# A change to a kernel

A Trainium2 kernel in Tile for eight cores. Each change is traced through the code before it is run; then its result is given, and at the end why.

## The reference

~~~python
import jax, jax.numpy as jnp
from jax import lax
import numpy as np
D_MODEL = 2048
BATCH = 1
SEQ = 256
DEPTH = 2
N_MIXERS = 2
GLA_HEADS = 4
GLA_DK = D_MODEL // 2
GLA_DV = D_MODEL
GLA_DK_HEAD = GLA_DK // GLA_HEADS
GLA_DV_HEAD = GLA_DV // GLA_HEADS
GLA_RANK = 16
GLA_TAU = 16.0
GLA_CHUNK = 64
FOX_HEADS = 16
FOX_HEAD_DIM = D_MODEL // FOX_HEADS
FOX_Q_BLOCK = 128
D_FF = 5632
CONV_WIDTH = 3
NORM_EPS = 1e-6
MOD_SCALE = 0.1
kernel_name = "hybrid_gla_fox_convffn_adaln"
def rmsnorm(x, gain):
    xf = x.astype(jnp.float32)
    xf = xf * lax.rsqrt(jnp.mean(xf * xf, axis=-1, keepdims=True) + NORM_EPS)
    return xf.astype(x.dtype) * gain
def gla_mixer(h, w_in, w_gate, b_gate, g_norm, w_out):
    bsz, seq, _ = h.shape
    n_chunks = seq // GLA_CHUNK
    proj = h @ w_in
    q, k, v, r, a = jnp.split(
        proj, [GLA_DK, 2 * GLA_DK, 2 * GLA_DK + GLA_DV, 2 * GLA_DK + 2 * GLA_DV], axis=-1)
    log_alpha = jax.nn.log_sigmoid((a @ w_gate + b_gate).astype(jnp.float32)) / GLA_TAU
    def chunks(t):
        return t.astype(jnp.float32).reshape(
            bsz, n_chunks, GLA_CHUNK, GLA_HEADS, -1).transpose(0, 3, 1, 2, 4)
    q = chunks(q) * (GLA_DK_HEAD ** -0.5)
    k = chunks(k)
    v = chunks(v)
    b = jnp.cumsum(chunks(log_alpha), axis=3)
    q_dec = q * jnp.exp(b)
    k_inv = k * jnp.exp(-b)
    causal = jnp.tril(jnp.ones((GLA_CHUNK, GLA_CHUNK), dtype=bool))
    attn = jnp.where(causal, jnp.einsum('bhnck,bhnsk->bhncs', q_dec, k_inv), 0.0)
    o_intra = jnp.einsum('bhncs,bhnsv->bhncv', attn, v)
    b_last = b[:, :, :, -1:, :]
    k_end = k * jnp.exp(b_last - b)
    chunk_decay = jnp.exp(b_last[:, :, :, 0, :])
    def step(state, xs):
        qd, kd, vv, dec = xs
        o = jnp.einsum('bhck,bhkv->bhcv', qd, state)
        state = dec[..., None] * state + jnp.einsum('bhck,bhcv->bhkv', kd, vv)
        return state, o
    state0 = jnp.zeros((bsz, GLA_HEADS, GLA_DK_HEAD, GLA_DV_HEAD), jnp.float32)
    xs = tuple(jnp.moveaxis(t, 2, 0) for t in (q_dec, k_end, v, chunk_decay))
    _, o_inter = lax.scan(step, state0, xs)
    o = o_intra + jnp.moveaxis(o_inter, 0, 2)
    o = o.transpose(0, 2, 3, 1, 4).reshape(bsz, seq, GLA_HEADS, GLA_DV_HEAD)
    o = rmsnorm(o, g_norm.reshape(GLA_HEADS, GLA_DV_HEAD).astype(jnp.float32))
    o = o.reshape(bsz, seq, GLA_DV).astype(h.dtype) * jax.nn.silu(r)
    return o @ w_out
def fox_mixer(h, w_in, b_f, q_gain, k_gain, w_out):
    bsz, seq, _ = h.shape
    proj = h @ w_in
    q, k, v, og, fl = jnp.split(proj, [D_MODEL, 2 * D_MODEL, 3 * D_MODEL, 4 * D_MODEL], axis=-1)
    q = rmsnorm(q.reshape(bsz, seq, FOX_HEADS, FOX_HEAD_DIM), q_gain) * (FOX_HEAD_DIM ** -0.5)
    k = rmsnorm(k.reshape(bsz, seq, FOX_HEADS, FOX_HEAD_DIM), k_gain)
    v = v.reshape(bsz, seq, FOX_HEADS, FOX_HEAD_DIM)
    q, k, v = (t.transpose(0, 2, 1, 3) for t in (q, k, v))
    log_f = jax.nn.log_sigmoid((fl + b_f).astype(jnp.float32))
    cum = jnp.cumsum(log_f, axis=1).transpose(0, 2, 1)
    n_blocks = seq // FOX_Q_BLOCK
    q_blocks = q.reshape(bsz, FOX_HEADS, n_blocks, FOX_Q_BLOCK, FOX_HEAD_DIM).transpose(2, 0, 1, 3, 4)
    cum_blocks = cum.reshape(bsz, FOX_HEADS, n_blocks, FOX_Q_BLOCK).transpose(2, 0, 1, 3)
    key_pos = jnp.arange(seq)
    def attend(args):
        qb, cb, blk = args
        q_pos = blk * FOX_Q_BLOCK + jnp.arange(FOX_Q_BLOCK)
        logits = (jnp.einsum('bhqd,bhkd->bhqk', qb, k).astype(jnp.float32)
                  + cb[..., None] - cum[:, :, None, :])
        logits = jnp.where(key_pos[None, :] <= q_pos[:, None], logits, -jnp.inf)
        p = jax.nn.softmax(logits, axis=-1)
        return jnp.einsum('bhqk,bhkd->bhqd', p.astype(v.dtype), v)
    o = lax.map(attend, (q_blocks, cum_blocks, jnp.arange(n_blocks)))
    o = o.transpose(1, 0, 3, 2, 4).reshape(bsz, seq, D_MODEL)
    o = o * jax.nn.sigmoid(og)
    return o @ w_out
def conv_ffn(h, w_up, conv_w, conv_b, w_down):
    u = h @ w_up
    u = lax.conv_general_dilated(
        u, conv_w[:, None, :].astype(u.dtype), window_strides=(1,),
        padding=[(CONV_WIDTH - 1, 0)], dimension_numbers=('NWC', 'WIO', 'NWC'),
        feature_group_count=2 * D_FF) + conv_b
    gate, val = jnp.split(u, 2, axis=-1)
    return (jax.nn.silu(gate) * val) @ w_down
def setup_float32(seed: int = 0) -> dict:
    key = jax.random.key(0)
    ks = jax.random.split(key, 24)
    n_gla = (DEPTH + 1) // 2
    n_fox = DEPTH // 2
    f32 = jnp.float32
    def w(k, shape, fan_in, scale=1.0):
        return (scale * fan_in ** -0.5) * jax.random.normal(k, shape, f32)
    def gain(k, shape):
        return 1.0 + 0.05 * jax.random.normal(k, shape, f32)
    gla_in = 2 * GLA_DK + 2 * GLA_DV + GLA_RANK
    fox_in = 4 * D_MODEL + FOX_HEADS
    return {
        "x": jax.random.normal(ks[0], (BATCH, SEQ, D_MODEL), f32),
        "c": jax.random.normal(ks[1], (BATCH, D_MODEL), f32),
        "w_mod": w(ks[2], (DEPTH, D_MODEL, 6 * D_MODEL), D_MODEL, MOD_SCALE),
        "b_mod": 0.02 * jax.random.normal(ks[3], (DEPTH, 6 * D_MODEL), f32),
        "norm_mix": gain(ks[4], (DEPTH, D_MODEL)),
        "norm_ffn": gain(ks[5], (DEPTH, D_MODEL)),
        "gla_w_in": w(ks[6], (n_gla, D_MODEL, gla_in), D_MODEL),
        "gla_w_gate": w(ks[7], (n_gla, GLA_RANK, GLA_DK), GLA_RANK),
        "gla_b_gate": 0.1 * jax.random.normal(ks[8], (n_gla, GLA_DK), f32),
        "gla_norm": gain(ks[9], (n_gla, GLA_DV)),
        "gla_w_out": w(ks[10], (n_gla, GLA_DV, D_MODEL), GLA_DV),
        "fox_w_in": w(ks[11], (n_fox, D_MODEL, fox_in), D_MODEL),
        "fox_b_f": 3.0 + 0.5 * jax.random.normal(ks[12], (n_fox, FOX_HEADS), f32),
        "fox_q_norm": gain(ks[13], (n_fox, FOX_HEAD_DIM)),
        "fox_k_norm": gain(ks[14], (n_fox, FOX_HEAD_DIM)),
        "fox_w_out": w(ks[15], (n_fox, D_MODEL, D_MODEL), D_MODEL),
        "ffn_w_up": w(ks[16], (DEPTH, D_MODEL, 2 * D_FF), D_MODEL),
        "ffn_conv_w": w(ks[17], (DEPTH, CONV_WIDTH, 2 * D_FF), CONV_WIDTH),
        "ffn_conv_b": 0.02 * jax.random.normal(ks[18], (DEPTH, 2 * D_FF), f32),
        "ffn_w_down": w(ks[19], (DEPTH, D_FF, D_MODEL), D_FF),
        "norm_final": gain(ks[20], (D_MODEL,)),
    }
def reference_float32(x, c, w_mod, b_mod, norm_mix, norm_ffn,
              gla_w_in, gla_w_gate, gla_b_gate, gla_norm, gla_w_out,
              fox_w_in, fox_b_f, fox_q_norm, fox_k_norm, fox_w_out,
              ffn_w_up, ffn_conv_w, ffn_conv_b, ffn_w_down, norm_final):
    cond = jax.nn.silu(c)
    for i in range(DEPTH):
        mod = (cond @ w_mod[i] + b_mod[i])[:, None, :]
        sh_m, sc_m, g_m, sh_f, sc_f, g_f = jnp.split(mod, 6, axis=-1)
        h = rmsnorm(x, norm_mix[i]) * (1.0 + sc_m) + sh_m
        j = i // N_MIXERS
        if i % N_MIXERS == 0:
            y = gla_mixer(h, gla_w_in[j], gla_w_gate[j], gla_b_gate[j], gla_norm[j], gla_w_out[j])
        else:
            y = fox_mixer(h, fox_w_in[j], fox_b_f[j], fox_q_norm[j], fox_k_norm[j], fox_w_out[j])
        x = x + (1.0 + g_m) * y
        h = rmsnorm(x, norm_ffn[i]) * (1.0 + sc_f) + sh_f
        x = x + (1.0 + g_f) * conv_ffn(h, ffn_w_up[i], ffn_conv_w[i], ffn_conv_b[i], ffn_w_down[i])
    return rmsnorm(x, norm_final)
_drawn_inputs = setup_float32
def setup_float32(seed=0):
    import zlib
    import numpy as np
    out = dict(_drawn_inputs(seed))
    spreads = {}
    factors = {'fox_q_norm': 8.0, 'fox_k_norm': 8.0, 'ffn_conv_b': 3.043}
    for name, (base, spread) in spreads.items():
        noise = np.random.default_rng([zlib.crc32(name.encode()), seed]).standard_normal(out[name].shape)
        drawn = base * np.exp(spread * noise) if base else spread * noise
        out[name] = __import__('jax').numpy.asarray(drawn.astype(out[name].dtype))
    for name, factor in factors.items():
        out[name] = (out[name] * factor).astype(out[name].dtype)
    return out
def setup_inputs():
    return {k: jnp.asarray(v).astype(jnp.bfloat16) for k, v in setup_float32(0).items()}
def reference(**inputs):
    out = reference_float32(**{k: v.astype(jnp.float32) for k, v in inputs.items()})
    return jax.tree.map(lambda v: v.astype(jnp.bfloat16), out)
~~~

## The kernel

This version passes the check below. Parts that the changes do not touch are left out, as marked.

~~~python
import numpy as np
import ml_dtypes
from concourse import mybir, bass
F32 = mybir.dt.float32
BF = mybir.dt.bfloat16
AF = mybir.ActivationFunctionType
OP = mybir.AluOpType
ALL8 = ("core_a", "core_b", "hbm")
HEAD4 = ("core_a", "core_b")
EPS = 1e-6
GROUPS = [list(range(8))]
T = 128
def input_shard_spec():
    return {
# ... lines 15 to 23 left out
        "fox_b_f": (None, ALL8),
# ... lines 25 to 30 left out
        return self.tile[k]
class Thread:
    def __init__(self, gen, prio):
# ... lines 34 to 40 stand in the diff
        self.wd = []
        self.t = 0.0
        self.ev = {}
        self.free_banks = list(range(self.NB))
        self.pool_free = self.dma_free = 0.0
        self.W, self.slot, self.cnt = {}, {}, {}
    def drive(self, threads):
        while threads:
            best, nxt = None, None
            for th in threads:
                w = th.cond()
                if w is None:
                    continue
                if w <= self.t:
                    if best is None or th.prio < best.prio:
                        best = th
                elif nxt is None or w < nxt:
                    nxt = w
            if best is None:
                if nxt is None:
                    raise RuntimeError("no thread can run")
                self.t = nxt
                continue
            try:
                r = next(best.gen)
            except StopIteration:
                threads.remove(best)
                continue
            best.cond = lambda: 0
            if not isinstance(r, tuple):
                self.t += r
            elif r[0] == "lat":
                best.cond = lambda w=self.t + r[1]: w
            elif r[0] == "until":
                best.cond = lambda w=r[1]: w
            elif r[0] == "ev":
                best.cond = lambda n=r[1]: self.ev.get(n)
            elif r[0] == "pr":
                best.prio = r[1]
            elif r[0] == "bank":
                best.cond = lambda n=r[1]: 0 if len(self.free_banks) >= n else None
    def set(self, name, lat=0):
        self.ev[name] = self.t + lat
    def ps(self, shape, dtype, name, keep=0):
        yield ("bank", 1 + keep)
        b = self.free_banks.pop(0)
        t = self.pp.tile(shape, dtype, tag=f"ps{b}", name=name, bufs=1)
        t_ = PS(t, b)
        return t_
    def rel(self, *tiles):
# ... lines 91 to 96 stand in the diff
                d.ins, self.wd[-self.WINDOW].ins.name,
                mybir.DependencyInfo(mybir.DependencyClass.Sync, mybir.DependencyReason.DATA),
                reason="stream window")
        self.wd.append(d)
# ... lines 101 to 106 stand in the diff
            if i >= n:
                yield ("ev", f"free:{tag}:{i - n}")
            if tag == "dnr":
                t, dst = self.dnr, self.dnr[0:64, :]
            elif tag == "wa":
                t = self.wa
                dst = t[:, :, 0:16] if i == 0 else t[:, :, 0:2]
            else:
                t = self.wp.tile(shape, BF, tag=f"{tag}{i % n}", name=key, bufs=1)
                dst = t[:]
            if tag == "up":
                dst = t[:].rearrange("p k (g c) -> p k g c", g=2)
                for j in range(2):
                    self.wload(dst[:, j], src(j))
            else:
                self.wload(dst, src)
            self.W[key], self.slot[key] = t, f"free:{tag}:{i}"
            size = 2 * 128 * int(np.prod(shape[1:]))
            self.dma_free = max(self.dma_free, self.t + 1400) + size / 330
            self.ev["w:" + key] = self.dma_free + 1500
            yield ("lat", 0)
# ... lines 128 to 130 left out
    def loads(self):
        ins, pid, hid = self.ins, self.pid, self.hid
        def mod(l, i):
            src = ins["w_mod"][l, :, bass.ds(pid * 256 + 2048 * i, 256)].rearrange("(p k) c -> p k c", k=16)
            for h in range(2):
                yield f"m{l}{i}{h}", "w4", [128, 8, 256], src[:, 8 * h:8 * h + 8, :]
        def cols(w, col, name):
            src = w[:, bass.ds(col, 256)].rearrange("(k p) c -> p k c", p=128)
            for h in range(2):
                yield f"{name}{h}", "w4", [128, 8, 256], src[:, 8 * h:8 * h + 8, :]
        def out(w, name):
            for k in range(2):
                yield f"{name}{k}", "w4", [128, 2048], w[128 * k:128 * k + 128, :]
        for l in range(2):
# ... lines 145 to 150 stand in the diff
            else:
                wi = ins["fox_w_in"][0]
                yield "wa1", "wa", [128, 16, 2], wi[:, bass.ds(pid * 2 + 8192, 2)].rearrange("(k p) c -> p k c", p=128)
                base = [pid * 256 + 2048 * i for i in range(4)]
            for i in (3, 2, 0, 1):
                yield from cols(wi, base[i], f"i{l}{i}")
            yield from out(ins["gla_w_out" if l == 0 else "fox_w_out"][0], f"o{l}")
# ... lines 158 to 160 left out
            for c in range(8):
                yield f"u{l}{c}", "up", [128, 2, 1408], lambda j, c=c, l=l: ins["ffn_w_up"][l][
                    256 * c + 128 * j:256 * c + 128 * j + 128, :].rearrange("p (g c) -> p g c", g=2)[
                        :, :, bass.ds(pid * 704, 704)]
            wd = ins["ffn_w_down"][l]
            for k in range(5):
                yield f"d{l}{k}", "w4", [128, 2048], wd[128 * k:128 * k + 128, :]
            yield f"d{l}5", "dnr", [64, 2048], wd[640:704, :]
# ... lines 169 to 175 stand in the diff
        bf = ml_dtypes.bfloat16
        idn = np.eye(128, dtype=np.float32)
# ... lines 178 to 275 stand in the diff
        self.nsr = 0
        self.wa = cp.tile([128, 16, 128], BF, name="wa")
# ... lines 278 to 284 stand in the diff
        self.dnr = cp.tile([128, 2048], BF, name="dnr")
        nc.gpsimd.memset(self.dnr[:], 0.0)
# ... lines 287 to 292 stand in the diff
            return ap[:, 128 * blk:128 * blk + 128]
        if blk < 10:
            o = 704 + 128 * (blk - 5)
            return ap[:, o:o + 128]
        return None
# ... lines 298 to 301 left out
    def mixed(ap):
        return ap.rearrange("p (g c) -> p g c", g=2)[:, :, 640:704]
    def coll(self, dst, src, lat, **kw):
        with self.tc.collective(replica_groups=GROUPS, shared_outs=[dst], sems=1) as cc:
            (recv,) = cc.sems
            inc = cc.remote_dma_broadcast_einops(dst, src, remote_sem=recv, **kw)
            cc.wait_inc(recv, inc, acquire=[dst])
# ... lines 309 to 311 left out
    def mods(self):
        nc = self.nc
        for l in range(2):
# ... lines 315 to 320 stand in the diff
                    for k in range(16):
                        nc.tensor.matmul(p[:, b:b + 1], self.W[keys[k // 8]][:, k % 8, 128 * b:128 * b + 128],
                                         self.cond[:, k:k + 1], start=k == 0, stop=k == 15)
# ... lines 324 to 335 stand in the diff
                self.set(f"mod{l}{i}", 300)
    def rstd(self, X, sq, selm, n):
        nc, ap = self.nc, self.apool
        ps = yield from self.ps([128, T], F32, "pssq")
        for b in range(2):
            nc.tensor.matmul(ps[:], self.onesb[:], sq[:, b, :], start=b == 0, stop=b == 1)
        yield 200
        yield ("lat", 100)
        row = ap.tile([1, T], F32, tag=f"row{X}", name="row", bufs=1)
        nc.vector.tensor_copy(row[:], ps[0:1, :])
        self.rel(ps)
        dst = self.srow[X]
        yield ("lat", 250)
        yield self.coll(dst[0:8, :], row[:], 2800, repeat="R p f -> S (R p) f")
        pb = yield from self.ps([128, T], F32, "pbc")
        nc.tensor.matmul(pb[:], selm[:], dst[:], start=True, stop=True)
# ... lines 352 to 356 left out
        self.rel(pb)
        yield ("lat", 600)
        return rs
    def norm(self, X):
# ... lines 361 to 367 stand in the diff
        nc.vector.tensor_tensor(xn[:], xs[:], rs[:].unsqueeze(1).to_broadcast([128, 2, T]), OP.mult)
        return xn
    def norm_ag(self, X, l, i):
        nc, ap = self.nc, self.apool
        xn = yield from self.norm(X)
        yield ("lat", 300)
        yield ("ev", f"mod{l}{i}")
        yield ("ev", f"mod{l}{i + 1}")
        sh, G = self.mod[l, i], self.mod[l, i + 1]
        if X == 1:
            yield ("ev", f"pay{l}{i}")
# ... lines 379 to 392 left out
    def rs_update(self, X, ysend, l, i):
# ... lines 394 to 398 left out
        ps = yield from self.ps([128, 2, T], F32, "psum_y")
# ... lines 400 to 408 left out
    def proj_out(self, X, lhs, rhs, nk, wkeys):
        nc = self.nc
        ys = self.apool.tile([128, 16, T], BF, tag=f"ysend{X}", name="ysend", bufs=1)
# ... lines 412 to 414 left out
        for g in range(4):
            ps = yield from self.ps([128, 4, T], F32, "pout", 1)
# ... lines 417 to 423 left out
            else:
                nc.vector.tensor_copy(ys[:, 4 * g:4 * g + 4, :], ps[:])
            self.rel(ps)
# ... lines 427 to 431 left out
    def inproj(self, X, l, h):
        nc = self.nc
        yield ("pr", 10 + 4 * l + X)
# ... lines 435 to 449 stand in the diff
            yield 1090
        done(3)
        yield ("ev", f"w:i{l}21")
        pv = yield from self.ps([128, 256], F32, "pv", 2)
        for hh in range(2):
            for k in range(8 * hh, 8 * hh + 8):
                nc.tensor.matmul(pv[:], mv(k), w(2, k), start=k == 0, stop=k == 15)
            yield 1070
        done(2)
        if l == 0:
            v = self.apool.tile([128, 256], BF, tag=f"v{X}", name="v", bufs=1)
        else:
            v = self.vx[X]
        nc.scalar.copy(v[:], pv[:])
        self.rel(pv)
        pqk = yield from self.ps([128, 4, T], F32, "pqk", 2)
        for i in range(4):
            if i % 2 == 0:
                yield ("ev", f"w:i{l}{i // 2}1")
            for k in range(16):
                nc.tensor.matmul(pqk[:, i, :], w(i // 2, k)[:, 128 * (i % 2):128 * (i % 2) + 128], mv(k),
                                 start=k == 0, stop=k == 15)
            yield 1090
# ... lines 473 to 489 stand in the diff
        nc.scalar.activation(er[:], pra[:, 0:2, :], AF.Exp, scale=-1.0)
        yield ("lat", 300)
        pz = yield from self.ps([128, 2, T], F32, "pz")
        for b in range(2):
            nc.tensor.matmul(pz[:, b, :], self.wg[:, 128 * b:128 * b + 128], aT[:], start=True, stop=True)
        yield 200
# ... lines 496 to 502 stand in the diff
        nc.scalar.activation(ab[:], ab[:], AF.Exp, scale=-1.0)
        nc.scalar.activation(ab[:], ab[:], AF.Ln, bias=1.0)
        self.sig_tail(er[:])
        yield ("lat", 900)
        ls, cs = mn, f2("cs")
        nc.vector.tensor_tensor(ls[:], mn[:], ab[:], OP.subtract)
        nc.vector.tensor_tensor_scan(fl(cs), self.scanm[:], fl(ls), 0.0, OP.mult, OP.add)
        c4 = cs[:].rearrange("p b (n c) -> p (b n) c", c=64)
        eb, enb, ed = f2("eb"), f2("enb"), f2("ed")
        nc.vector.tensor_tensor(ed[:].rearrange("p b (n c) -> p (b n) c", c=64),
                                c4[:, :, 63:64].to_broadcast([128, 4, 64]), c4, OP.subtract)
# ... lines 514 to 524 left out
        sr = er
# ... lines 526 to 567 left out
        po = yield from self.ps([128, 2, T], F32, "po")
        for d in range(2):
            last = [(n, kb) for n in range(2) if n in Sb for kb in range(2)]
            nc.tensor.matmul(po[:, d, :], v[:, 128 * d:128 * d + 128], am[:], start=True, stop=False)
            for i, (n, kb) in enumerate(last):
                nc.tensor.matmul(po[:, d, 64 * n:64 * n + 64], Sb[n][:, kb, 128 * d:128 * d + 128],
                                 qd[:, kb, 64 * n:64 * n + 64], start=False, stop=i == len(last) - 1)
        yield 500
        yield ("lat", 100)
        sq = ap.tile([128, 2, T], BF, tag=f"sq{X}", name="sqo", bufs=1)
# ... lines 578 to 584 stand in the diff
        og = b2(f"og{X}")
        nc.vector.tensor_tensor(og[:], o1[:], rs[:].unsqueeze(1).to_broadcast([128, 2, T]), OP.mult)
        self.set(f"mix{l}{X}")
        yield ("lat", 400)
        wo = lambda k, m: self.W[f"o{l}{k}"][:, 128 * m:128 * m + 128]
# ... lines 590 to 610 stand in the diff
                         start=True, stop=True)
        yield 270
        yield ("lat", 400)
        nc.vector.tensor_tensor(mn[:], ab[:], mn[:], OP.subtract)
        init = 0.0 if X == 0 else self.cum[:, T - 1:T]
        nc.vector.tensor_tensor_scan(cum[:], self.onesf[0:2, :], mn[:], init, OP.mult, OP.add)
        self.cum = cum
        ks = slice(T * X, T * X + T)
        nh, nl = self.ncum
        nc.vector.tensor_copy(nh[0:2, ks], cum[:])
        nc.vector.tensor_tensor(nl[0:2, ks], cum[:], nh[0:2, ks], OP.subtract)
        rs = f4("rsk")
        nc.scalar.activation(rs[:], pss[:], AF.Ln, scale=1.0 / 128, bias=self.epst[:, 0:1])
        nc.scalar.activation(rs[:], rs[:], AF.Exp, scale=-0.5)
# ... lines 625 to 631 stand in the diff
        qh, ql = b4("qh")[:, 0:2, :], b4("ql")[:, 0:2, :]
        kh, kl = self.kx
        nc.scalar.copy(qh, qk[:, 0:2, :])
        nc.scalar.copy(kh[:, :, ks], qk[:, 2:4, :])
        nc.vector.tensor_tensor(ql, qk[:, 0:2, :], qh, OP.subtract)
        nc.vector.tensor_tensor(kl[:, :, ks], qk[:, 2:4, :], kh[:, :, ks], OP.subtract)
        yield ("lat", 1300)
        S = T * (X + 1)
        pl = yield from self.ps([128, 2, 256], F32, "plog")
        for hd in range(2):
            o = pl[:, hd, 0:S]
            nc.tensor.matmul(o, qh[:, hd, :], kh[:, hd, 0:S], start=True, stop=False)
            nc.tensor.matmul(o, qh[:, hd, :], kl[:, hd, 0:S], start=False, stop=False)
            nc.tensor.matmul(o, ql[:, hd, :], kh[:, hd, 0:S], start=False, stop=False)
            nc.tensor.matmul(o, self.selh[hd], nh[:, 0:S], start=False, stop=False)
            nc.tensor.matmul(o, self.selh[hd], nl[:, 0:S], start=False, stop=False)
            nc.tensor.matmul(pl[:, hd, S - T:S], self.ident, self.neg, start=False, stop=True)
# ... lines 649 to 651 left out
        nc.scalar.activation(er[:], pra[:, 0:2, :], AF.Exp, scale=-1.0)
        self.rel(pra)
# ... lines 654 to 660 stand in the diff
        self.rel(pl)
# ... lines 662 to 668 stand in the diff
        yield ("lat", 700)
        ppt = yield from self.ps([128, 2, 2, T], BF, "ppt")
        for hd in range(2):
            for sb in range(X + 1):
# ... lines 673 to 679 stand in the diff
        po = yield from self.ps([128, 2, T], F32, "pof")
        for hd in range(2):
            for sb in range(X + 1):
                nc.tensor.matmul(po[:, hd, :], self.vx[sb][:, 128 * hd:128 * hd + 128], pT[:, hd, sb, :],
# ... lines 684 to 687 left out
        nc.vector.tensor_tensor(og[:], po[:], er[:], OP.mult)
        self.rel(po)
        self.set(f"mix{l}{X}")
# ... lines 691 to 693 left out
    def ffn(self, X, l, h):
        nc, ap = self.nc, self.apool
        cw = self.cw[l]
# ... lines 697 to 699 left out
        G = ap.tile([128, 6, T], F32, tag="G", name="G", bufs=1)
        V = ap.tile([128, 6, T], BF, tag="V", name="V", bufs=1)
        E = ap.tile([128, 6, T], F32, tag="E", name="E", bufs=1)
        act = self.act[X]
        def sig(bl, pa=slice(0, 128)):
            nc.scalar.activation(E[pa, bl, :], G[pa, bl, :], AF.Exp, scale=-1.0)
            self.sig_tail(E[pa, bl, :])
        def mul(bl, pa=slice(0, 128)):
# ... lines 708 to 711 left out
        for g in range(4):
            blks = order[3 * g:3 * g + 3]
            ps = yield from self.ps([128, 3, T + 2], F32, "pup", 2)
            for j, blk in enumerate(blks):
                for k in range(16):
                    if g == 0 and j == 0 and k % 2 == 0:
                        if k and k % 4 == 0:
                            yield 280
                        yield ("ev", f"w:u{l}{k // 2}")
                    lhs = self.blkcols(up(k), blk) if blk < 10 else self.um[:, k, :]
                    nc.tensor.matmul(ps[:, j, :], lhs, h[:, k // 2, k % 2, :], start=k == 0, stop=k == 15)
                yield 1110 if (g, j) != (0, 0) else 280
            if g == 0 and X == 0:
                for c in range(8):
                    nc.vector.tensor_copy(self.um[:, 2 * c:2 * c + 2, :].rearrange("p k (g c) -> p k g c", g=2),
# ... lines 727 to 745 stand in the diff
                sig(slice(0, 2))
            elif g == 1:
                mul(slice(0, 2))
                sig(slice(2, 3))
            elif g == 2:
# ... lines 751 to 762 left out
    def final(self, X):
# ... lines 764 to 769 left out
        pt = yield from self.ps([128, 256], BF, "ptf")
# ... lines 771 to 780 left out
    def half(self, X):
        yield ("pr", 1)
        h = yield from self.norm_ag(X, 0, 0)
        for l in range(2):
            ys = yield from (self.gla if l == 0 else self.fox)(X, l, h)
            yield from self.rs_update(X, ys, l, 2)
            h = yield from self.norm_ag(X, l, 3)
            ys = yield from self.ffn(X, l, h)
            yield from self.rs_update(X, ys, l, 5)
            if l == 0:
                h = yield from self.norm_ag(X, 1, 0)
        yield from self.final(X)
    def run(self):
        tc, nc, ins = self.tc, self.nc, self.ins
        with tc.sbuf_pool(name="cp", bufs=1) as cp, tc.sbuf_pool(name="wp", bufs=1) as wp, \
                tc.sbuf_pool(name="hp", bufs=1) as hp, tc.sbuf_pool(name="ap", bufs=1) as apool, \
                tc.psum_pool(name="pp", bufs=1) as pp, tc.manual_schedule():
            self.cp, self.wp, self.hp, self.apool, self.pp = cp, wp, hp, apool, pp
            self.mod = {}
            self.setup(cp, pp)
# ... lines 801 to 809 stand in the diff
~~~

## The check

Each version is built for the chip and then run in the instruction-level simulator with its race detector on. The run must end, and the outputs must be finite and agree with the reference within bounds. A version can fail by a data race, a semaphore race, a deadlock, NaN or inf, wrong values, a read of memory that it has not written, or a refusal by the build. The simulator fills memory that was never written with NaN and refuses most reads of bytes that still belong to an earlier tile. Tile gives a tile its slot at its first write; tiles of one tag take their slots in the order in which the code first writes them, while other ready work may be reordered; a deadlock over slots is found when the kernel is built. The race detector takes semaphore waits and drains, with what follows from them, as order. Queue order serves between TensorE's matmuls and transposes, except in the row-tile case below; on another engine it does not order a compute instruction's write after an earlier compute instruction's read, whatever the distance. It also counts as data races, when nothing orders them, two engines on one PSUM bank and 32-partition quadrant, reads included; two matmuls from different row tiles of one tiling mode into one bank and quadrant; and two Pool instructions in which different Q7 cores both read or both write the same 16 partitions, the cores being counted from each operand's start partition. A wait on an engine's compute instruction covers its earlier compute instructions. Most reads of SBUF or PSUM bytes last written under another tensor's name are refused, padding included.

## Change 1, to the kernel above

~~~diff
--- before.py
+++ after.py
@@ -34,7 +34,7 @@
         self.gen, self.prio, self.cond = gen, prio, lambda: 0
 class K:
     NB = 8
-    WINDOW = 3
+    WINDOW = 4
     NS = {"w4": 16, "up": 8, "dnr": 1, "wa": 1}
     def __init__(self, tc, ins, outs):
         self.tc, self.nc, self.ins, self.out = tc, tc.nc, ins, outs[0]
@@ -91,6 +91,15 @@
         for t in tiles:
             self.free_banks.append(t.bank)
     def wload(self, out, in_):
+        if out.shape[0] == 128 and len(out.shape) == 3 and out.shape[1] == 8:
+            for j in (0, 4):
+                self.wload1(out[:, j:j + 4], in_[:, j:j + 4])
+        elif len(out.shape) == 2 and out.shape[1] == 2048:
+            for j in (0, 1024):
+                self.wload1(out[:, j:j + 1024], in_[:, j:j + 1024])
+        else:
+            self.wload1(out, in_)
+    def wload1(self, out, in_):
         d = self.nc.sync.dma_start(out=out, in_=in_)
         if len(self.wd) >= self.WINDOW:
             self.tc.add_manual_dep(
@@ -101,6 +110,10 @@
         return d
     def loader(self):
         for key, tag, shape, src in self.loads():
+            if tag is None:
+                src()
+                self.set("late", 3000)
+                continue
             i = self.cnt.get(tag, 0)
             self.cnt[tag] = i + 1
             n = self.NS[tag]
@@ -145,6 +158,8 @@
             yield from mod(l, 0)
             yield from mod(l, 1)
             if l == 0:
+                yield None, None, None, self.late_loads
+            if l == 0:
                 wi = ins["gla_w_in"][0]
                 yield "wa0", "wa", [128, 16, 16], wi[:, 6144:6160].rearrange("(k p) c -> p k c", p=128)
                 base = [hid * 256, hid * 256 + 1024, pid * 256 + 2048, pid * 256 + 4096]
@@ -169,7 +184,6 @@
             yield from mod(l, 5)
     def setup(self, cp, pp):
         nc, ins = self.nc, self.ins
-        nc.scalar.preload_act_table_set("natural_log_exp_and_others")
         pid = nc.sync.partition_id()
         self.pid = pid
         self.hid = pid // 2
@@ -178,98 +192,81 @@
         s = np.arange(128)
         neg = np.where(s[None, :] <= s[:, None], 0.0, -1e30).astype(np.float32)
         bd = ((s[:, None] <= s[None, :]) & (s[:, None] // 64 == s[None, :] // 64)).astype(np.float32)
-        scanm = np.ones((128, 256), np.float32)
-        scanm[:, ::64] = 0.0
         sel = np.zeros((128, 256), np.float32)
         sel[0, :128] = 1.0
         sel[1, 128:] = 1.0
         cst = np.concatenate([idn, neg, bd, sel], 1).astype(bf)
+        q = nc.scalar
         cb = cp.tile([128, 640], BF, name="cb")
-        nc.scalar.dma_start(out=cb[:], in_=nc.inline_tensor(cst, name="cst_bf")[:, :])
-        self.ident, self.neg, self.bd = cb[:, 0:128], cb[:, 128:256], cb[:, 256:384]
-        self.selh = [cb[:, 384:512], cb[:, 512:640]]
-        self.scanm = cp.tile([128, 256], F32, name="scanm")
-        nc.vector.memset(self.scanm[:], 1.0)
-        for i in range(4):
-            nc.vector.memset(self.scanm[:, 64 * i:64 * i + 1], 0.0)
-        self.onesb = cp.tile([128, 128], BF, name="onesb")
-        nc.vector.memset(self.onesb[:], 1.0)
-        self.onesf = cp.tile([128, 128], F32, name="onesf")
-        nc.vector.memset(self.onesf[:], 1.0)
+        q.dma_start(out=cb[:], in_=nc.inline_tensor(cst, name="cst_bf")[:, :])
+        ct = cp.tile([128, 16], BF, name="ct")
+        q.dma_start(out=ct[:], in_=ins["c"][0, :].rearrange("(p k) -> p k", p=128))
+        xt = self.apool.tile([128, 2, 256], BF, tag="Sb00", name="xt", bufs=1)
+        q.dma_start(out=xt[:], in_=ins["x"][0].rearrange("(h p) d -> p h d", p=128))
+        R = 14
+        rows = cp.tile([R, 256], BF, name="rows")
+        q.dma_start(out=rows[0:2, :], in_=ins["norm_mix"][:, :])
+        apid = nc.scalar.partition_id()
+        q.dma_start(out=rows[2:14, :],
+                    in_=ins["b_mod"].rearrange("l (i d) -> (l i) d", i=6)[:, bass.ds(apid * 256, 256)])
         tb = np.zeros((8, 128), np.float32)
         for r in range(8):
             for p in range(8):
                 tb[r, p] = float(p // 2 == r // 2)
         tbl = nc.inline_tensor(tb, name="cst_sel")
-        selc = cp.tile([128, 1], F32, name="selc")
-        nc.sync.dma_start(out=selc[:], in_=tbl[bass.ds(pid, 1), :].rearrange("o p -> p o"))
-        self.self_ = cp.tile([128, 128], F32, name="self_")
-        nc.vector.tensor_scalar(self.self_[:], self.onesf[:], selc[:, 0:1], None, OP.mult)
+        nc.scalar.preload_act_table_set("natural_log_exp_and_others")
+        self.ident, self.neg, self.bd = cb[:, 0:128], cb[:, 128:256], cb[:, 256:384]
+        self.selh = [cb[:, 384:512], cb[:, 512:640]]
+        self.onesb = cp.tile([128, 128], BF, name="onesb")
+        nc.vector.memset(self.onesb[:], 1.0)
+        self.onesf = cp.tile([128, 128], F32, name="onesf")
+        nc.vector.memset(self.onesf[:], 1.0)
         self.epst = cp.tile([128, 1], F32, name="epst")
         nc.vector.memset(self.epst[:], EPS)
-        xt = self.apool.tile([128, 2, 256], BF, tag="Sb00", name="xt", bufs=1)
-        nc.sync.dma_start(out=xt[:], in_=ins["x"][0].rearrange("(h p) d -> p h d", p=128))
-        ct = cp.tile([128, 16], BF, name="ct")
-        nc.scalar.dma_start(out=ct[:], in_=ins["c"][0, :].rearrange("(p k) -> p k", p=128))
-        R = 22
-        rows = cp.tile([R, 256], BF, name="rows")
-        nc.vector.memset(rows[:], 0.0)
-        q = nc.scalar
-        q.dma_start(out=rows[0:2, :], in_=ins["norm_mix"][:, :])
-        q.dma_start(out=rows[2:4, :], in_=ins["norm_ffn"][:, :])
-        q.dma_start(out=rows[4:5, :], in_=ins["norm_final"][:].rearrange("(o d) -> o d", o=1))
-        for l in range(2):
-            nc.sync.dma_start(
-                out=rows[5 + 6 * l:11 + 6 * l, :],
-                in_=ins["b_mod"][l, :].rearrange("(i d) -> i d", i=6)[:, bass.ds(pid * 256, 256)])
-        q.dma_start(out=rows[17:18, :], in_=ins["gla_b_gate"][:, :])
-        q.dma_start(out=rows[18:19, :], in_=ins["gla_norm"][:, :])
-        q.dma_start(out=rows[19:20, 0:128], in_=ins["fox_q_norm"][:, :])
-        q.dma_start(out=rows[20:21, 0:128], in_=ins["fox_k_norm"][:, :])
-        q.dma_start(out=rows[21:22, 0:2], in_=ins["fox_b_f"][:, :])
-        crow = []
-        for l in range(2):
-            cr = self.apool.tile([4, 1408], BF, tag=f"ysend{l}", name=f"cr{l}", bufs=1)
-            for hh in range(2):
-                nc.sync.dma_start(out=cr[0:3, 704 * hh:704 * hh + 704],
-                                  in_=ins["ffn_conv_w"][l, :, bass.ds(pid * 704 + 5632 * hh, 704)])
-                nc.sync.dma_start(out=cr[3:4, 704 * hh:704 * hh + 704],
-                                  in_=ins["ffn_conv_b"][l:l + 1, bass.ds(pid * 704 + 5632 * hh, 704)])
-            crow.append(cr)
         e = cp.tile([128, 16], F32, name="ce")
         nc.scalar.activation(e[:], ct[:], AF.Exp, scale=-1.0)
         self.cond = cp.tile([128, 16], BF, name="cond")
         self.sig_tail(e[:])
-        nc.vector.tensor_tensor(self.cond[:], ct[:], e[:], OP.mult)
         self.xs = [cp.tile([128, 2, T], F32, name=f"xs{i}") for i in range(2)]
         for h in range(2):
             pt = pp.tile([128, 2, T], BF, tag=f"ps{h}", name="ptx", bufs=1)
             for b in range(2):
                 nc.tensor.transpose(pt[:, b, :], xt[:, h, 128 * b:128 * b + 128], self.ident)
             nc.vector.tensor_copy(self.xs[h][:], pt[:])
+        nc.vector.tensor_tensor(self.cond[:], ct[:], e[:], OP.mult)
         cols = cp.tile([128, 2, R], F32, name="cols")
         pt = pp.tile([128, 2, R], BF, tag="ps2", name="ptc", bufs=1)
         for b in range(2):
             nc.tensor.transpose(pt[:, b, :], rows[:, 128 * b:128 * b + 128], self.ident[0:R, 0:R])
         nc.vector.tensor_copy(cols[:], pt[:])
-        self.cols = cols
+        self.cols0 = cols
         cols1 = cp.tile([128, 2, R], F32, name="cols1")
         nc.vector.tensor_scalar(cols1[:], cols[:], 1.0, None, OP.add)
         self.cols1 = cols1
-        qg = cp.tile([128, 1], F32, name="qg")
-        nc.vector.tensor_scalar(qg[:], cols[:, 0, 19:20], 128 ** -0.5, None, OP.mult)
-        self.qg = qg
-        self.cw = []
-        for l in range(2):
-            pt = pp.tile([128, 11, 4], BF, tag=f"ps{3 + l}", name="ptw", bufs=1)
-            cm = cp.tile([4, 2, 64], BF, name=f"cm{l}")
-            nc.vector.tensor_copy(cm[:], self.mixed(crow[l][:]))
-            for blk in range(11):
-                src = self.blkcols(crow[l][:], blk) if blk < 10 else cm[:].rearrange("p g c -> p (g c)")
-                nc.tensor.transpose(pt[:, blk, :], src, self.ident[0:4, 0:4])
-            w = cp.tile([128, 11, 4], F32, name=f"cw{l}")
-            nc.vector.tensor_copy(w[:], pt[:])
-            self.cw.append(w)
+        late = cp.tile([8, 256], BF, name="late")
+        nc.vector.memset(late[:], 0.0)
+        def late_loads():
+            q = nc.sync
+            selc = cp.tile([128, 1], F32, name="selc")
+            q.dma_start(out=selc[:], in_=tbl[bass.ds(pid, 1), :].rearrange("o p -> p o"))
+            q.dma_start(out=self.wg[0:16, :], in_=ins["gla_w_gate"][0])
+            q.dma_start(out=late[0:1, :], in_=ins["gla_b_gate"][:, :])
+            q.dma_start(out=late[1:2, :], in_=ins["gla_norm"][:, :])
+            q.dma_start(out=late[2:4, :], in_=ins["norm_ffn"][:, :])
+            q.dma_start(out=late[4:5, :], in_=ins["norm_final"][:].rearrange("(o d) -> o d", o=1))
+            q.dma_start(out=late[5:6, 0:128], in_=ins["fox_q_norm"][:, :])
+            q.dma_start(out=late[6:7, 0:128], in_=ins["fox_k_norm"][:, :])
+            q.dma_start(out=late[7:8, 0:2], in_=ins["fox_b_f"][:, :])
+            crow = []
+            for l in range(2):
+                cr = self.apool.tile([4, 1408], BF, tag=f"ysend{l}", name=f"cr{l}", bufs=1)
+                q.dma_start(out=cr[0:3, :].rearrange("w (g c) -> w g c", g=2),
+                            in_=ins["ffn_conv_w"][l].rearrange("w (g c) -> w g c", g=2)[:, :, bass.ds(pid * 704, 704)])
+                q.dma_start(out=cr[3:4, :].rearrange("w (g c) -> w g c", g=2),
+                            in_=ins["ffn_conv_b"][l:l + 1].rearrange("w (g c) -> w g c", g=2)[:, :, bass.ds(pid * 704, 704)])
+                crow.append(cr)
+            self.late = selc, late, crow
+        self.late_loads = late_loads
         self.srow = [cp.tile([128, T], F32, name=f"srow{i}") for i in range(2)]
         for r_ in self.srow:
             nc.gpsimd.memset(r_[:], 0.0)
@@ -278,7 +275,6 @@
         nc.gpsimd.memset(self.wa[:], 0.0)
         self.wg = cp.tile([128, 256], BF, name="wg")
         nc.gpsimd.memset(self.wg[:], 0.0)
-        q.dma_start(out=self.wg[0:16, :], in_=ins["gla_w_gate"][0])
         self.act = [cp.tile([128, 6, T], BF, name=f"act{i}") for i in range(2)]
         for a in self.act:
             nc.gpsimd.memset(a[:, 5, :], 0.0)
@@ -287,6 +283,40 @@
         self.ncum = [cp.tile([128, 256], BF, name=f"ncum{i}") for i in range(2)]
         for a in self.ncum:
             nc.gpsimd.memset(a[:], 0.0)
+    def late_setup(self):
+        nc, cp = self.nc, self.cp
+        yield ("ev", "late")
+        selc, late, crow = self.late
+        self.scanm = cp.tile([128, 256], F32, name="scanm")
+        nc.vector.memset(self.scanm[:], 1.0)
+        for i in range(4):
+            nc.vector.memset(self.scanm[:, 64 * i:64 * i + 1], 0.0)
+        self.self_ = cp.tile([128, 128], F32, name="self_")
+        nc.vector.tensor_scalar(self.self_[:], self.onesf[:], selc[:, 0:1], None, OP.mult)
+        cols = cp.tile([128, 2, 8], F32, name="cols_late")
+        pt = yield from self.ps([128, 2, 8], BF, "ptl")
+        for b in range(2):
+            nc.tensor.transpose(pt[:, b, :], late[:, 128 * b:128 * b + 128], self.ident[0:8, 0:8])
+        nc.vector.tensor_copy(cols[:], pt[:])
+        self.rel(pt)
+        self.cols = cols
+        qg = cp.tile([128, 1], F32, name="qg")
+        nc.vector.tensor_scalar(qg[:], cols[:, 0, 5:6], 128 ** -0.5, None, OP.mult)
+        self.qg = qg
+        self.cols_bf = cols[:, 0, 7:8]
+        self.cw = []
+        for l in range(2):
+            cm = cp.tile([4, 2, 64], BF, name=f"cm{l}")
+            nc.vector.tensor_copy(cm[:], self.mixed(crow[l][:]))
+            pt = yield from self.ps([128, 11, 4], BF, "ptw")
+            for blk in range(11):
+                src = self.blkcols(crow[l][:], blk) if blk < 10 else cm[:].rearrange("p g c -> p (g c)")
+                nc.tensor.transpose(pt[:, blk, :], src, self.ident[0:4, 0:4])
+            w = cp.tile([128, 11, 4], F32, name=f"cw{l}")
+            nc.vector.tensor_copy(w[:], pt[:])
+            self.rel(pt)
+            self.cw.append(w)
+        self.set("late2")
     @staticmethod
     def blkcols(ap, blk):
         if blk < 5:
@@ -315,6 +345,8 @@
             for i, kind in enumerate(("sh", "scm", "g", "sh", "scf", "g")):
                 p = None
                 keys = [f"m{l}{i}{h}" for h in range(2)]
+                if (l, i) == (0, 2):
+                    yield ("ev", "late2")
                 yield ("ev", "w:" + keys[1])
                 p = yield from self.ps([128, 2], F32, "pmod", 1)
                 for b in range(2):
@@ -324,12 +356,12 @@
                 yield 950
                 self.wfree(*keys)
                 r = self.cp.tile([128, 2], F32, name=f"mod{l}{i}")
-                base = (self.cols if kind == "sh" else self.cols1)[:, :, 5 + 6 * l + i]
+                base = (self.cols0 if kind == "sh" else self.cols1)[:, :, 2 + 6 * l + i]
                 nc.vector.tensor_tensor(r[:], p[:], base, OP.add)
                 if kind.startswith("sc"):
-                    row = l if kind == "scm" else 2 + l
+                    gain = self.cols0[:, :, l] if kind == "scm" else self.cols[:, :, 2 + l]
                     r2 = self.cp.tile([128, 2], F32, name=f"modg{l}{i}")
-                    nc.vector.tensor_tensor(r2[:], r[:], self.cols[:, :, row], OP.mult)
+                    nc.vector.tensor_tensor(r2[:], r[:], gain, OP.mult)
                     r = r2
                 self.rel(p)
                 self.mod[l, i] = r
@@ -361,7 +393,7 @@
         nc, ap = self.nc, self.apool
         xs = self.xs[X]
         sq = ap.tile([128, 2, T], BF, tag=f"sq{X}", name="sq", bufs=1)
-        nc.scalar.activation(sq[:], xs[:], AF.Square)
+        nc.vector.tensor_tensor(sq[:], xs[:], xs[:], OP.mult)
         yield ("lat", 400)
         rs = yield from self.rstd(X, sq, self.onesf, 2048)
         xn = ap.tile([128, 2, T], F32, tag=f"xn{X}", name="xn", bufs=1)
@@ -435,15 +467,16 @@
         mv = lambda k: h[:, k // 2, k % 2, 2:]
         w = lambda i, k: self.W[f"i{l}{i}{k // 8}"][:, k % 8, :]
         done = lambda i: self.wfree(f"i{l}{i}0", f"i{l}{i}1") if X == 1 else None
-        pra = yield from self.ps([128, 3, T], F32, "pra", 2)
+        pa = yield from self.ps([128, T], F32, "pa", 2)
         yield ("ev", f"w:wa{l}")
         for k in range(16):
-            nc.tensor.matmul(pra[:, 2, :], self.W[f"wa{l}"][:, k, :], mv(k), start=k == 0, stop=k == 15)
+            nc.tensor.matmul(pa[:], self.W[f"wa{l}"][:, k, :], mv(k), start=k == 0, stop=k == 15)
         yield 1090
         if X == 1:
             self.wfree(f"wa{l}")
         self.set(f"pa{l}{X}", 100)
         yield ("ev", f"w:i{l}31")
+        pra = yield from self.ps([128, 2, T], F32, "pra", 2)
         for b in range(2):
             for k in range(16):
                 nc.tensor.matmul(pra[:, b, :], w(3, k)[:, 128 * b:128 * b + 128], mv(k), start=k == 0, stop=k == 15)
@@ -473,17 +506,16 @@
             if i % 2:
                 done(i // 2)
         yield ("pr", 1)
-        return pqk, pra, v
-    def gate(self, X, l, pra):
-        nc, ap = self.nc, self.apool
-        yield ("ev", f"pa{l}{X}")
+        return pqk, pra, pa, v
     def gla(self, X, l, h):
         nc, ap = self.nc, self.apool
-        pqk, pra, v = yield from self.inproj(X, l, h)
+        yield ("ev", "late2")
+        pqk, pra, pa, v = yield from self.inproj(X, l, h)
         if X == 1:
             yield ("ev", f"mix{l}0")
         aT = ap.tile([128, T], BF, tag="aT", name="aT", bufs=1)
-        nc.scalar.copy(aT[:], pra[:, 2, :])
+        nc.scalar.copy(aT[:], pa[:])
+        self.rel(pa)
         f2 = lambda n: ap.tile([128, 2, T], F32, tag="f" + n, name=n, bufs=1)
         fl = lambda t: t[:].rearrange("p b t -> p (b t)")
         er = f2("er")
@@ -496,7 +528,7 @@
         yield ("lat", 100)
         ab, mn = f2("ab"), f2("mn")
         for b in range(2):
-            bg = self.cols[:, b, 17:18]
+            bg = self.cols[:, b, 0:1]
             nc.scalar.activation(ab[:, b, :], pz[:, b, :], AF.Abs, bias=bg)
             nc.vector.tensor_scalar(mn[:, b, :], pz[:, b, :], bg, 0.0, OP.add, OP.min)
         self.rel(pz)
@@ -578,7 +610,7 @@
         nc.scalar.activation(sq[:], po[:], AF.Square)
         o1 = er
         for d in range(2):
-            nc.vector.scalar_tensor_tensor(o1[:, d, :], po[:, d, :], self.cols[:, d, 18:19], sr[:, d, :], OP.mult, OP.mult)
+            nc.vector.scalar_tensor_tensor(o1[:, d, :], po[:, d, :], self.cols[:, d, 1:2], sr[:, d, :], OP.mult, OP.mult)
         self.rel(po)
         yield ("lat", 300)
         rs = yield from self.rstd(X, sq, self.self_, 512)
@@ -590,21 +622,23 @@
         return (yield from self.proj_out(X, wo, lambda k: og[:, k, :], 2, [f"o{l}0", f"o{l}1"]))
     def fox(self, X, l, h):
         nc, ap = self.nc, self.apool
-        pqk, pra, v = yield from self.inproj(X, l, h)
+        yield ("ev", "late2")
+        pqk, pra, pa, v = yield from self.inproj(X, l, h)
         if X == 1:
             yield ("ev", f"mix{l}0")
-        pa = pra[:, 2, :]
-        b4 = lambda n: ap.tile([128, 4, T], BF, tag="b" + n, name=n, bufs=1)
-        f4 = lambda n: ap.tile([128, 4, T], F32, tag="f" + n, name=n, bufs=1)
+        share = {"sqk": "fab", "qh": "fmn", "ql": "fcs", "rsk": "S0", "qk": "S1"}
+        b4 = lambda n: ap.tile([128, 4, T], BF, tag=share[n], name=n, bufs=1)
+        f4 = lambda n: ap.tile([128, 4, T], F32, tag=share[n], name=n, bufs=1)
         f1 = lambda n: ap.tile([2, T], F32, tag="f" + n, name=n, bufs=1)
-        ab, mn, cum = f1("fab"), f1("fmn"), f1(f"fcum{X}")
-        bfc = self.cols_bf[0:2, 0:1]
+        ab, mn, cum = f1("lab"), f1("lmn"), f1(f"fcum{X}")
+        bfc = self.cols_bf[0:2]
         sq = b4("sqk")
         nc.scalar.activation(sq[:], pqk[:], AF.Square)
         nc.scalar.activation(ab[:], pa[0:2, :], AF.Abs, bias=bfc)
         nc.vector.tensor_scalar(mn[:], pa[0:2, :], bfc, 0.0, OP.add, OP.min)
         nc.scalar.activation(ab[:], ab[:], AF.Exp, scale=-1.0)
         nc.scalar.activation(ab[:], ab[:], AF.Ln, bias=1.0)
+        self.rel(pa)
         yield ("lat", 500)
         pss = yield from self.ps([128, 4, T], F32, "pss")
         nc.tensor.matmul(pss[:].rearrange("p a t -> p (a t)"), self.onesb[:], sq[:].rearrange("p a t -> p (a t)"),
@@ -625,7 +659,7 @@
         self.rel(pss)
         yield ("lat", 1000)
         qk = f4("qk")
-        for i, g in enumerate((self.qg[:, 0:1], self.cols[:, 0, 20:21])):
+        for i, g in enumerate((self.qg[:, 0:1], self.cols[:, 0, 6:7])):
             nc.vector.scalar_tensor_tensor(qk[:, 2 * i:2 * i + 2, :], pqk[:, 2 * i:2 * i + 2, :], g,
                                            rs[:, 2 * i:2 * i + 2, :], OP.mult, OP.mult)
         self.rel(pqk)
@@ -654,7 +688,7 @@
         nm = ap.tile([128, 2], F32, tag="nm", name="nm", bufs=1)
         nc.vector.tensor_reduce(nm[:], pl[:, :, 0:S], mybir.AxisListType.X, OP.max, negate=True)
         yield ("lat", 500)
-        p = ap.tile([128, 2, 256], F32, tag="frsk", name="p", bufs=1)
+        p = ap.tile([128, 2, 256], F32, tag="S0", name="p", bufs=1)
         sm = ap.tile([128, 2], F32, tag="sm", name="sm", bufs=1)
         for hd in range(2):
             nc.scalar.activation(p[:, hd, 0:S], pl[:, hd, 0:S], AF.Exp, bias=nm[:, hd:hd + 1], accum_out=sm[:, hd:hd + 1])
@@ -662,7 +696,7 @@
         yield ("lat", 700)
         rc = ap.tile([128, 2], F32, tag="rc", name="rc", bufs=1)
         nc.vector.reciprocal(rc[:], sm[:])
-        pn = ap.tile([128, 2, 256], BF, tag="pn", name="pn", bufs=1)
+        pn = ap.tile([128, 2, 256], BF, tag="feb", name="pn", bufs=1)
         for hd in range(2):
             nc.vector.tensor_scalar(pn[:, hd, 0:S], p[:, hd, 0:S], rc[:, hd:hd + 1], None, OP.mult)
         self.sig_tail(er[:])
@@ -673,7 +707,7 @@
                 nc.tensor.transpose(ppt[:, hd, sb, :], pn[:, hd, T * sb:T * sb + T], self.ident)
         yield 150 * (X + 1)
         yield ("lat", 100)
-        pT = ap.tile([128, 2, 2, T], BF, tag="pT", name="pT", bufs=1)
+        pT = ap.tile([128, 2, 2, T], BF, tag="fenb", name="pT", bufs=1)
         nc.vector.tensor_copy(pT[:, :, 0:X + 1, :], ppt[:, :, 0:X + 1, :])
         self.rel(ppt)
         yield ("lat", 500)
@@ -727,19 +761,21 @@
                                           self.W[f"u{l}{c}"][:].rearrange("p k (g c) -> p k g c", g=2)[:, :, :, 640:704])
             if g == 3 and X == 1:
                 self.wfree(*[f"u{l}{c}" for c in range(8)])
+            u = ap.tile([128, 3, T + 2], F32, tag="u", name="u", bufs=2)
+            nc.scalar.copy(u[:, 0:len(blks)], ps[:, 0:len(blks)])
             for j, blk in enumerate(blks):
                 c = lambda i: cw[:, blk, i:i + 1]
-                t = ap.tile([128, T], F32, tag="t", name="t", bufs=2)
+                t = ap.tile([128, T], F32, tag="t", name="t", bufs=3)
                 nc.scalar.activation(t[:], ps[:, j, 2:], AF.Identity, scale=c(2), bias=c(3))
                 t2 = ap.tile([128, T], F32, tag="t2", name="t2", bufs=2)
-                nc.vector.scalar_tensor_tensor(t2[:], ps[:, j, 1:T + 1], c(1), t[:], OP.mult, OP.add)
+                nc.vector.scalar_tensor_tensor(t2[:], u[:, j, 1:T + 1], c(1), t[:], OP.mult, OP.add)
                 if blk < 10:
                     dst = G[:, blk, :] if blk < 5 else V[:, blk - 5, :]
-                    nc.vector.scalar_tensor_tensor(dst, ps[:, j, 0:T], c(0), t2[:], OP.mult, OP.add)
+                    nc.vector.scalar_tensor_tensor(dst, u[:, j, 0:T], c(0), t2[:], OP.mult, OP.add)
                 else:
-                    nc.vector.scalar_tensor_tensor(G[0:64, 5, :], ps[0:64, j, 0:T], cw[0:64, blk, 0:1], t2[0:64, :],
+                    nc.vector.scalar_tensor_tensor(G[0:64, 5, :], u[0:64, j, 0:T], cw[0:64, blk, 0:1], t2[0:64, :],
                                                    OP.mult, OP.add)
-                    nc.vector.scalar_tensor_tensor(V[0:64, 5, :], ps[64:128, j, 0:T], cw[64:128, blk, 0:1],
+                    nc.vector.scalar_tensor_tensor(V[0:64, 5, :], u[64:128, j, 0:T], cw[64:128, blk, 0:1],
                                                    t2[64:128, :], OP.mult, OP.add)
             self.rel(ps)
             if g == 0:
@@ -801,9 +837,7 @@
             self.kx = [cp.tile([128, 2, 256], BF, name=f"kx{i}") for i in range(2)]
             self.vx = [cp.tile([128, 256], BF, name=f"vx{i}") for i in range(2)]
             self.um = cp.tile([128, 16, 128], BF, name="um")
-            self.cols_bf = cp.tile([128, 1], F32, name="cols_bf")
-            nc.vector.tensor_copy(self.cols_bf[:], self.cols[:, 0, 21:22])
-            self.drive([Thread(self.loader(), 0), Thread(self.half(0), 1), Thread(self.half(1), 1),
+            self.drive([Thread(self.loader(), 0), Thread(self.late_setup(), 1.2), Thread(self.half(0), 1), Thread(self.half(1), 1),
                         Thread(self.mods(), 1.5)])
 def kernel(tc, ins, outs):
     K(tc, ins, outs).run()
~~~

### Trace

1. Hunks in diff order.
 - WINDOW goes from 3 to 4.
 - `wload` splits [128,8,*] and [*,2048] loads in two through `wload1`.
 - `loader` takes a `tag is None` item, and `loads` yields `late_loads` after mod(0,1).
 - `setup`: the activation table preload moves, `rows` shrinks from 22 to 14 rows, b_mod goes to the scalar queue with `apid`, and `late`, `selc`, `wg` and `crow` loads move into `late_loads`.
 - `late_setup` is a new thread building `scanm`, `self_`, `cols`, `qg`, `cols_bf` and `cw`, and setting `late2`.
 - `mods` re-indexes its columns and waits for `late2` at (0,2).
 - `norm` squares on VectorE.
 - `inproj` puts the wa product in its own bank `pa`; `gla` and `fox` wait for `late2` and re-index.
 - `fox` scratch moves to tags fab, fmn, fcs, S0, S1, feb, fenb.
 - `ffn` copies `ps` to `u` and reads its shifted taps there.
 - `run` adds the thread and drops the `cols_bf` tile.

2. Split loads. For w4 [128,8,256], j=0 and 4 write k 0..3 and 4..7 from the same slice of the source. For [128,2048] and dnr [64,2048], j=0 and 1024 cover all columns. `up` passes `dst[:, j]`, shape [128,2,704], whose middle size is 2, so it stays whole. wa has middle size 16 and stays whole. Every byte is still written once. The window edge now names `self.wd[-4]`, an earlier DMA on the same issuing engine, so no backward edge arises.

3. Do rows come up unwritten, now that the memset of `rows` is gone? R=14; `rows[0:2, :]` takes norm_mix and `rows[2:14, :]` takes twelve b_mod rows, "(l i) d", 256 wide. 2+12=14, so the transposes of `rows[:, 128*b:...]` read only written bytes. The offset register belongs to the issuing engine: `apid = nc.scalar.partition_id()` with `q = nc.scalar`. Transposed output is 14 bf16 per b, 28 bytes, even and 4-byte aligned, which meets the PSUM page of the Trainium skill on two-byte transposes writing pairs.

4. `late` rows: `nc.vector.memset(late[:], 0.0)` covers all 8x256, then DMAs fill rows 0, 1, 2:4, 4, 5, 6, 7. Overlapping writes to one tile are ordered by Tile. Index map: b_gate 0, gla_norm 1, norm_ffn 2 and 3, norm_final 4, q 5, k 6, b_f 7. Uses: `self.cols[:, b, 0:1]`, `[:, d, 1:2]`, `[:, :, 2 + l]`, `cols[:, 0, 5:6]`, `6:7`, `7:8`. All agree. `final` is left out, but norm_final sat at column 4 before and sits at 4 now, so an unchanged index is still right.

5. mods indices: base `2 + 6 * l + i` with l=0,i=0 gives row 2, l=0,i=5 gives 7, l=1,i=5 gives 13. The gain for scm is `cols0[:, :, l]`, the norm_mix row. For scf it is the late column; first at (0,4), after the `late2` wait at (0,2) in the same sequential generator.

6. Are late values used before Python has created them? `self.cols`, `scanm`, `self_` are used in gla after `yield ("ev", "late2")`; `cw` is used in ffn, later in the same half; `qg` and `cols_bf` in fox. The first `norm_ag` uses mod00, mod01 and `onesf`, all available. `late_loads` refers to `self.wg`, made further down in `setup`, but the closure runs only in `drive`.

7. Could the start deadlock? The loader reaches mod(0,0), mod(0,1) (w4 indices 0..3) with no wait, runs `src()`, and sets "late" 3000 later. `late_setup` needs one bank at a time and releases each. mods(0,2) then proceeds. No thread that `late_setup` needs waits on `late2`, so there is no cycle.

8. `crow` under tags ysend0 and ysend1: written in `late_loads`, last read in `late_setup` before `late2`. The first real `ysend` write is in proj_out, after `late2`. The DMA rearrangement fills cr[0:3] and cr[3:4], both as 2x704 columns, which is the former two-half layout. `mixed` and `blkcols` then read four written rows.

9. PSUM banks. In `inproj` one half may hold pa, pra and pqk: three. Each is taken with keep=2. With X=1 parked on mix{l}0 holding three and X=0 holding three, two remain. gla X=0 drops pa before pz; fox drops pa before pss. If both stand at pqk holding two each, four are free and three are asked. Part of gla's bank use is left out, but visible requests there ask for one, and pout asks for two when X=0 has released its early tiles. No stuck state shows. `pra[:, 2, :]` has no remaining printed reader; `gate`, with its wait, had no printed caller.

10. Shared tags: can fox X=0 first write "fab" or "S0" while gla X=1 still has accesses to come? That would be a slot cycle. mod(0,0) and mod(0,1) take w4 indices 0..3, i0 takes 4..11, o0 takes 12 and 13. A later load into those two slots must await `free:w4:12` and `13`. The passage between is partly left out, but mods 2, 3, 4 (six), d0 (five) and mod5 (two) bring the count to 27, so mod(1,0) takes 27 and 28, mod(1,1) 29 and 30, and index 28 needs o00 free.

11. The lines that free o0 are left out; if, as with `done`, the free comes at X == 1, then wa1 and all i1 weights follow gla X=1's projection. fox's first scratch write needs every one of those weights through `inproj`. Even without that line, i0 slots (reused by indices 20..27) free only `if X == 1`, so gla X=1 has at least finished its in-projection. Between fox halves, X=1 waits on mix10, set after `og`, when pT, pn and er are consumed.

12. Within fox: rs (S0) is last read forming qk; p takes S0 only afterwards. sqk 4x128x2 = 1024 B equals 2x128x4 in fab; pn and pT are 1024 B too. Only written parts are read: at X=0, pn 0:128 and sb=0. f1 names become flab and flmn, free of collision with fab and fmn. `self.cols_bf[0:2]` is a [2,1] pointer scalar at partition 0, as needed.

13. ffn: `u[:, 0:len(blks)]` gets 3 blocks, and 2 in the last group; the taps read exactly those j. Block 10 with `u[64:128]`, `cw[64:128]`, `t2[64:128]`: the new SBUF pair starts in quadrant 2 together, so the vector-engine page's hang condition for inputs in different quadrants is not met. `u` is written by ScalarE and read by VectorE in different tiles, with Tile's semaphores between. bufs=2 suffices, since each u ends its reads before the next group. Then `rel(ps)` follows all reads.

14. `norm`'s square takes two copies of one SBUF tensor at equal partitions, legal. Scratch space shrinks overall: fox's five private tiles, pn and pT go, against about 3.6 KB for u and t.

15. Weighing: the riskiest new access is fox scratch on gla's tags, closed by the w4 slot order as far as printed, with the hidden free of o0 as residue; next is bank pressure from `pa`. No certain fault was found. The forecast is that the version passes.

Verdict before the run: it passes the check (chance of passing: 82 in 100).

### Result

The version passed the check.

## Why change 1 passed

A near version produced NaN or inf:

~~~text
concourse.bass_interp.WorkerFailure: Worker process crashed during simulation: 1 (exit code 1), 2 (exit code 1), 3 (exit code 1), 4 (exit code 1), 5 (exit code 1), 6 (exit code 1), 7 (exit code 1), 8 (exit code 1)
Worker 1 raised bass_rust.NonfiniteError: ptl_275 has 510 nan elements, 24.90234375%
(The other workers' errors are in this exception's `raised`, and on stderr.)
~~~

From that version to this one:

~~~diff
--- before.py
+++ after.py
@@ -244,9 +244,10 @@
         nc.vector.tensor_scalar(cols1[:], cols[:], 1.0, None, OP.add)
         self.cols1 = cols1
+        late = cp.tile([8, 256], BF, name="late")
+        nc.vector.memset(late[:], 0.0)
         def late_loads():
             q = nc.sync
             selc = cp.tile([128, 1], F32, name="selc")
             q.dma_start(out=selc[:], in_=tbl[bass.ds(pid, 1), :].rearrange("o p -> p o"))
-            late = cp.tile([8, 256], BF, name="late")
             q.dma_start(out=self.wg[0:16, :], in_=ins["gla_w_gate"][0])
             q.dma_start(out=late[0:1, :], in_=ins["gla_b_gate"][:, :])
~~~

The near version shows one place where this change can break, the `late` tile. Its DMAs leave parts unwritten: rows 5 and 6 receive only `0:128`, and row 7 only `0:2`. `late_setup` nevertheless transposes all eight rows in both 128-column halves into `ptl`. `nc.vector.memset(late[:], 0.0)` in `setup` supplies the rest. It is issued before `drive` runs `late_loads`, and Tile orders the DMA writes after it.

The near version allocated `late` inside `late_loads` with no memset. Its message counts 510 NaN in `ptl`, 24.90234375% of 128×2×8 = 2048. The unwritten source elements are 128 + 128 + 254 = 510, an exact match. The second half of `ptl` has 3×128 = 384 of them, and column 7 of the first half has 126.

The deciding rule comes from the check and the message: never-written memory holds NaN, and the NaN that reaches `ptl` stops the run. In the passing kernel before the change, the same three short rows sat in `rows` and were covered by `nc.vector.memset(rows[:], 0.0)`. The new `rows` has no memset because its DMAs fill all 14 full rows.

After the copy into `cols`, the printed readers of the three short rows use only `cols[:, 0, 5:6]`, `6:7` and two partitions of `7:8`, none of which is padding. What the padding would do without the simulator's NaN was not run.

On a chip. No chip run of this version is shown, and a pass in the simulator leaves that open.

The trace in hindsight. Step 4 decided it, through "covers all 8x256". One statement there is false: "DMAs fill rows 0, 1, 2:4, 4, 5, 6, 7". Rows 5 and 6 get 128 of 256 columns and row 7 gets 2, so 510 elements depend on the memset. Step 15 then ranked the fox scratch tags as the riskiest access and did not mention this padding. Step 13 is also wrong in saying that `u` is written and read "in different tiles": in each group ScalarE writes and VectorE reads the same tile `u`, and Tile's semaphores order the two.

Steps 9 to 11 rested partly on left-out lines: gla's bank use, the release of `o0`, and the six loads counted for mods 2 to 4. The pass settles the doubts over bank pressure and slot order for the check, though not the unseen lines themselves.

To carry over. When small rows are repacked into a new tile that is then transposed whole, compare the columns each load writes with the full width read, and find the line that initialises the remainder.
